# A change to a kernel

A Trainium2 kernel in raw Bass. Each change is traced through the code before it is run; then its result is given, and at the end why.

## The inputs

From the reference program:

~~~python
D_MODEL = 1024
BATCH = 1
SEQ = 512
DEPTH = 1
D_MIX = D_MODEL
ATTN_HEAD_DIM = 64
ATTN_HEADS = (D_MIX // 2) // ATTN_HEAD_DIM
ATTN_KV_HEADS = 2
ATTN_WIDTH = ATTN_HEADS * ATTN_HEAD_DIM
ATTN_KV_WIDTH = ATTN_KV_HEADS * ATTN_HEAD_DIM
WINDOW = 128
BLOCK = 128
ROPE_THETA = 10000.0
GLA_HEADS = 4
GLA_WIDTH = D_MIX - ATTN_WIDTH
GLA_DV = GLA_WIDTH // GLA_HEADS
GLA_DK = GLA_DV // 2
GLA_QK_WIDTH = GLA_HEADS * GLA_DK
GLA_GATE_RANK = 16
GLA_GATE_TAU = 16.0
GLA_CHUNK = 64
D_FF = 2816
PLE_DIM = 256
EPS = 1e-6
IN_SIZES = (ATTN_WIDTH, ATTN_KV_WIDTH, ATTN_KV_WIDTH,
            GLA_QK_WIDTH, GLA_QK_WIDTH, GLA_WIDTH, GLA_GATE_RANK, GLA_WIDTH)
D_IN = sum(IN_SIZES)
DEPTH_2 = 2
MEM_LEN = 256
BLOCK_Q = 128
CONV_W = 3
CONV_CH = D_MODEL // 2
DIFF_HEADS = 4
DIFF_HEAD_DIM = 64
DIFF_V_DIM = 2 * DIFF_HEAD_DIM
DIFF_QK = DIFF_HEADS * 2 * DIFF_HEAD_DIM
DIFF_WIDTH = DIFF_HEADS * DIFF_V_DIM
EVEN_IN = 3 * CONV_CH + 2 * DIFF_QK + DIFF_WIDTH
SB_HEADS = 16
def setup_inputs(seed=0):
    out = dict(first_inputs(seed))
    for name, value in second_inputs(seed + 1).items():
        if name != "x":
            out[name + "_2"] = value
    return out
def setup_inputs(seed=0):
    import zlib
    import numpy as np
    out = dict(_drawn_inputs(seed))
    spreads = {}
    factors = {'q_norm': 8.0,
     'k_norm': 7.386,
     'attn_sinks': 8.0,
     'ple_gate_norm': 4.704,
     'norm_xattn_2': 8.0,
     'norm_mem_2': 8.0,
     'norm_ffn_2': 3.997,
     'even_q_gain_2': 7.149,
     'even_k_gain_2': 7.4,
     'even_subln_2': 6.174,
     'x_q_gain_2': 8.0,
     'x_k_gain_2': 8.0}
    for name, (base, spread) in spreads.items():
        noise = np.random.default_rng([zlib.crc32(name.encode()), seed]).standard_normal(out[name].shape)
        drawn = base * np.exp(spread * noise) if base else spread * noise
        out[name] = __import__('jax').numpy.asarray(drawn.astype(out[name].dtype))
    for name, factor in factors.items():
        out[name] = (out[name] * factor).astype(out[name].dtype)
    return out
~~~

## The kernel

This version passes the check below. Parts that the changes do not touch are left out, as marked.

~~~python
from contextlib import ExitStack
import concourse.bass as bass
import numpy as np
from concourse import mybir
P = 128
SEQ = 512
D = 1024
KT = D // P
DFF = 2816
FT = DFF // P
EPS = 1e-6
NEG = -1e30
TILES = 16
SLAB = TILES * P
NB = SEQ // P
# ... lines 16 to 50 left out
SLIDE_ITEMS = [(t, b) for t in range(4) for b in range(NB)]
DIFF_ITEMS = [(h, b) for h in range(4) for b in range(NB)]
CROSS_ITEMS = [(h, half) for h in range(4) for half in range(2)]
# ... lines 54 to 58 left out
CROSS_BESIDE = [("keys", 1), ("values", 1), ("keys", 2), ("keys", 3), ("half", 2), ("half", 2), ("half", 3), ("half", 3)]
# ... lines 60 to 64 left out
LEVELS = 7
# ... lines 66 to 75 left out
MASKED = 4
# ... lines 77 to 95 left out
    def done(self, sem):
        k = sem.name
        self.n[k] = self.n.get(k, 0) + 1
        self.eng.wait_ge(sem, self.i * self.per.get(k, 0) + self.n[k])
# ... lines 100 to 107 left out
def build(nc, wstream, gains, conv_w, lam_in, base, rope, later, gla_masks, alibi, gate_up,
          x_in, p_in, mem_in, out):
    ctx = ExitStack()
    with ctx:
        def sb(name, shape, dt=FP32, scope=ctx):
            return scope.enter_context(nc.sbuf_tensor(name, shape, dt))
# ... lines 114 to 134 left out
        sq = sb("sq", [P, 2, SEQ])
# ... lines 136 to 140 left out
            od_hi_even = sb("od_hi_even", [P, 2, FAR], FP32R, s)
        sums = sb("sums", [P, SEQ])
        tmp = sb("tmp", [P, SEQ])
        ident_r = sb("ident_r", [P, P], FP32R)
        neg_sinks = sb("neg_sinks", [P, 8])
        def gcol(name, k=0, n=1):
            return g_sb[:, GAIN[name] + k:GAIN[name] + k + n]
        with ExitStack() as s:
            h_hi = sb("h_hi", [P, 8, SEQ], FP32R, s)
            h_lo = sb("h_lo", [P, 8, SEQ], FP32R, s)
            sil = sb("sil", [P, 2, SEQ], FP32, s)
            with ExitStack() as t:
                conv_buf = sb("conv_buf", [P, 2, SEQ], FP32, t)
                u_buf = sb("u_buf", [P, 2, SEQ], FP32, t)
                cw = sb("cw", [P, FT, 2, 3], FP32, t)
                pl_p = sb("pl_p", [P, 2, SEQ], FP32, t)
            pl_e = sb("pl_e", [P, KT, SEQ], FP32, s)
            pl_hi = sb("pl_hi", [P, 2, SEQ], FP32R, s)
            pl_lo = sb("pl_lo", [P, 2, SEQ], FP32R, s)
        with ExitStack() as s:
            m1_gq = sb("m1_gq", [P, 2, SEQ], FP32, s)
            m1_gk = sb("m1_gk", [P, 2, SEQ], FP32, s)
            m1_gv = sb("m1_gv", [P, NB, SEQ], FP32, s)
            m1_gog = sb("m1_gog", [P, 4, SEQ], FP32, s)
            m1_b = sb("m1_b", [P, 2, SEQ], FP32, s)
            m1_q = sb("m1_q", [P, 4, SEQ], FP32, s)
            m1_la = sb("m1_la", [P, 2, SEQ], FP32, s)
            gl_end = sb("gl_end", [P, 2, NB], FP32, s)
# ... lines 169 to 185 stand in the diff
            ev_y = sb("ev_y", [P, 4, SEQ], FP32, s)
            ev_q = sb("ev_q", [P, 4, SEQ], FP32, s)
            ev_k = sb("ev_k", [P, 4, SEQ], FP32, s)
            ev_v = sb("ev_v", [P, NB, SEQ], FP32, s)
            ev_c = sb("ev_c", [P, 2, SEQ], FP32, s)
            ev_s = sb("ev_s", [P, 3, 2, SEQ], FP32, s)
            ev_pt = sb("ev_pt", [P, 2, SEQ], FP32, s)
            ev_bias = sb("ev_bias", [P, 4, SEQ], FP32R, s)
            ev_lam = sb("ev_lam", [P, 4, 64], FP32, s)
        with ExitStack() as s:
            cr_q = sb("cr_q", [P, KT, SEQ], FP32, s)
            with ExitStack() as t:
                cr_m = sb("cr_m", [P, KT, MEM], FP32, t)
            cr_s = sb("cr_s", [P, 2, 2, MEM], FP32, s)
            cr_pt = sb("cr_pt", [P, 2, 4 * P], FP32, s)
            cr_k = sb("cr_k", [P, KT, MEM], FP32, s)
            cr_mhi = sb("cr_mhi", [P, KT, MEM], FP32R, s)
            cr_mlo = sb("cr_mlo", [P, KT, MEM], FP32R, s)
            cr_v = sb("cr_v", [P, 2, D], FP32, s)
        with ExitStack() as s:
            od_q = sb("od_q", [P, KT, SEQ], FP32, s)
            od_k = sb("od_k", [P, KT, SEQ], FP32, s)
            od_v = sb("od_v", [P, NB, D], FP32, s)
            od_mask = sb("od_mask", [P, 3, P], FP32, s)
            od_later = sb("od_later", [P, 3, P], FP32R, s)
            od_a = sb("od_a", [P, 2, TRI], FP32, s)
        ps = ctx.enter_context(nc.psum_tensor("ps", [P, 8, SEQ], FP32))
        w_landed = [sem(f"w_landed{i}") for i in range(2)]
# ... lines 214 to 243 left out
        v_step = sem("v_step")
# ... lines 245 to 262 left out
        gl_x_ready = sem("gl_x_ready")
        gl_kend_ready = sem("gl_kend_ready")
        gl_c_ready = sem("gl_c_ready")
        gl_qk_ready = sem("gl_qk_ready")
        gl_p_ready = sem("gl_p_ready")
        gl_a_ready = sem("gl_a_ready")
        gl_kt_ready = sem("gl_kt_ready")
        gl_kn_ready = sem("gl_kn_ready")
# ... lines 271 to 292 left out
        a_made = sem("a_made")
        stick_ready = sem("stick_ready")
        o_read = sem("o_read")
        aux = {k: sem("landed_" + k) for k in
               ["m1_c", "gup", "gl_mask", "p", "bias", "lam", "mem0", "mem1", "taps0", "taps1", "od_mask"]}
        out_written = sem("out_written")
        SS = 4
        JOB_BANKS = [4, 7]
        def pair_of(c):
            if AT_MIX1 + MIX1_FIRST <= c < AT_MIX1 + MIX1_FIRST + 2:
                return 0
            if AT_MIX1 + MIX1_SLABS <= c < AT_MIX1 + MIX1_SLABS + DOWN:
                return [5, 0, 2, 5][c - AT_MIX1 - MIX1_SLABS]
            if AT_EVEN + EVEN_FIRST <= c < AT_EVEN + EVEN_SLABS:
                return 2
            if c == AT_EVEN + EVEN_SLABS:
                return 6
            return 2 * (c % 2)
        def acc(c, j):
            return ps[:, pair_of(c) + j, :]
        def acc_rows(c):
            b = pair_of(c)
            return ps[:, b:b + 2, :].rearrange("p b (r n) -> p (b r) n", r=2)
        def scores_of(it, j, w):
            return ps[:, 4 + 2 * (it % 2) + j, 0:w]
        def piece_of_slab(tile, q):
            n = KT // PIECES * P
            return tile.rearrange("p (j q n) -> p j q n", j=2, q=PIECES, n=n)[:, :, q, :]
# ... lines 321 to 326 stand in the diff
            return m1_c[:, 0:2 * SEQ].rearrange("p (t n) -> p t n", t=2)
        def keys_bank(at):
            return 2 * (at % 2)
        rs_emb = rs[:, 0, :]
        def emb_bank(o):
            b = pair_of(AT_EMB)
            return ps[:, [b, b + 1, 5, 6, 7][o % 5], :]
        def query_bank(job):
            return 6 + job % 2
        def unit_bank(u):
            return [4, 6, pair_of(AT_ODD + ODD_SLABS - 2)][u]
        def unit_z(u):
            return ps[:, unit_bank(u):unit_bank(u) + 2, 0:UNIT_COLUMNS[u]]
        def stick_bank(t):
            return pair_of(AT_ODD + ODD_SLABS - 1) + t % 2
        def unit_parts(t, u):
            at, w = UNIT_AT[u], UNIT_COLUMNS[u]
            if u == 0 and t % 2 == 0:
                tiles = (od_s_even, od_hi_even, od_lo_even)
            else:
                tiles = (od_s, od_hi, od_lo)
            return [tile[:, :, at:at + w] for tile in tiles]
        def head_sums():
            return ps[:, 4:6, 256:512]
        def spread(ap, n):
            return ap.unsqueeze(1).to_broadcast([ap.shape[0], n, ap.shape[1]])
        block = ctx.enter_context(nc.Block())
        @block.sync
# ... lines 355 to 388 left out
        def _(pe):
            n = {"op": 0, "h": 0, "sq": 0, "job": 0, "rot": 0, "it": 0, "xsq": 0, "norm": 0, "pair": 0}
# ... lines 391 to 395 left out
            def to_features(c, off=0, hi=op_hi, lo=op_lo, kt=KT, cols=SEQ, wait=None, last=False,
# ... lines 397 to 399 left out
                for k in range(kt):
# ... lines 401 to 407 left out
                    for j in range(2):
                        o, w = acc(c, j)[:, 0:cols], slice((j * kt + k) * P, (j * kt + k + 1) * P)
# ... lines 410 to 427 left out
            def sum_squares(tiles, mat=ones, cols=SEQ, bank=None):
# ... lines 429 to 431 left out
                for k in range(tiles):
                    pe.wait_ge(sq_ready, n["sq"] + 1)
                    mm_(ps[:, bank, 0:cols], mat, sq[:, n["sq"] % 2, 0:cols],
                        start=(k == 0), stop=(k == tiles - 1)).then_inc(sq_summed, 1)
                    n["sq"] += 1
# ... lines 437 to 451 left out
            def sum_pair():
# ... lines 453 to 455 left out
                mm_(ps[:, query_bank(n["job"]), :], ones, sq[:, n["sq"] % 2, :], start=True, stop=True
                    ).then_inc(sq_summed, 2)
                n["sq"] += 2
                n["job"] += 1
            def by_halves(c, kt, half, hi=h_hi, lo=h_lo, last=False):
                start_slab(c)
                for j in range(2):
                    for k in range(kt):
                        o, w = acc(c, j), slice((j * kt + k) * P, (j * kt + k + 1) * P)
# ... lines 465 to 469 left out
                    mm.then_inc(slab_done if j else half, 1)
            def embeddings(c):
                start_slab(c)
                pe.wait_ge(p_cut, 2)
                for o in range(KT):
                    if o >= 5:
                        pe.wait_ge(emb_kept, o - 4)
                    for k in range(2):
                        w = slice((o * 2 + k) * P, (o * 2 + k + 1) * P)
# ... lines 479 to 482 left out
            def mlp(at, emb=False):
                def up(c, off=0, wait=None, pieces=False):
                    to_features(c, off, wait=wait, pieces=pieces)
                def down(c, size, off, h, emb=False):
                    for d in range(DOWN):
                        if c + d == SLABS - 1:
                            by_halves(c + d, size, half_done)
                        else:
                            to_features(c + d, off, h_hi, h_lo, size, wait=(h_ready, h) if d == 0 else None)
# ... lines 492 to 515 left out
            def quarter_features(c, q, halves_first=False):
# ... lines 517 to 519 left out
                for k in range(KT // 2 * upper, KT // 2 * (upper + 1)):
                    w = slice((j * KT + k) * P, (j * KT + k + 1) * P)
# ... lines 522 to 528 left out
            def eighth_features(c, e):
# ... lines 530 to 532 left out
                for k in range(2 * (e % 4), 2 * (e % 4) + 2):
                    w = slice((j * KT + k) * P, (j * KT + k + 1) * P)
# ... lines 535 to 553 left out
            def attention(slabs, items, score_parts, p_blocks, outputs, turn_banks, between, scored=None):
                i0, N, T = n["it"], len(items), len(turn_banks)
                pe.wait_ge(rs_used, n["job"])
                for i in range(N + 3):
                    if i < N:
# ... lines 559 to 562 left out
                        parts = score_parts(i, *items[i])
                        for o, l, r, _ in parts:
                            mm_(o, l, r, start=True, stop=False, skip_group_check=True)
                        for o, _, _, bias in parts:
# ... lines 567 to 618 left out
            def slide_scores(i, t, b):
                lo = max(b - 1, 0) * P
                w = (b + 1) * P - lo
                return [(ps[:, 4 + 2 * (i % 2) + j, 0:w], m1_q[64 * j:64 * j + 64, t, b * P:(b + 1) * P],
                         m1_k[64 * j:64 * j + 64, lo:(b + 1) * P], m1_band[:, 2 * P - w:2 * P]) for j in range(2)]
            def slide_between(i):
                if i < len(SLIDE_ITEMS):
                    eighth_positions(AT_MIX1 + MIX1_FIRST + i // 8, i % 8)
                else:
                    eighth_features(AT_MIX1 + MIX1_FIRST + i // 8, i % 8)
            def slide_blocks(it, t, b):
                return [m1_s[:, it % 3, j, a * P:(a + 1) * P] for j in range(2) for a in range(2 if b else 1)]
            def slide_out(it, t, b):
                w = 2 if b else 1
                if b == 0 and t >= 1:
                    pe.wait_ge(slide_copied, t)
                for a in range(w):
                    for j in range(2):
                        mm = mm_(ps[64 * j:64 * j + 64, 3, b * P:(b + 1) * P],
                                 m1_v[:, b - w + 1 + a, 64 * j:64 * j + 64],
                                 m1_pt[:, it % 2, (j * w + a) * P:(j * w + a + 1) * P],
                                 start=(a == 0), stop=(a == w - 1))
                mm.then_inc(pv_ready, 1)
            pe.wait_ge(rot_read, n["rot"])
            pe.wait_ge(z_ready, 2)
            pe.wait_ge(ident_ready, 1)
            pe.wait_ge(band_ready, 1)
            attention(AT_MIX1 + MIX1_FIRST, SLIDE_ITEMS, slide_scores, slide_blocks, slide_out, [2],
                      slide_between)
# ... lines 648 to 654 stand in the diff
                    if 0 < l <= MASKED:
                        pe.wait_ge(gl_a_ready, 2 * (l - 1) + bp + 1)
                    elif l > MASKED:
                        pe.wait_ge(gl_c_ready, 2 * (l - 1 - MASKED) + bp + 1)
                    elif bp:
                        pe.wait_ge(gl_s_ready, NB - 1)
                    for b in range(2):
                        for t in range(2):
                            for j in range(2):
                                o = (2 * b + t) * P
                                at = slice((2 * bp + b) * P, (2 * bp + b + 1) * P)
                                mm = mm_(ps[:, 4 + 2 * bp + j, o:o + P], k[64 * j:64 * j + 64, t, at],
                                         q[64 * j:64 * j + 64, t, at], start=True, stop=True)
                    mm.then_inc(gl_p_ready, 1)
                for e in beside:
                    gl_fill(e)
            def gl_fill(e):
                eighth_features(AT_MIX1 + MIX1_FIRST + e // 8, e % 8)
            pe.wait_ge(gl_kend_ready, 1)
            for t in range(2):
                for b in range(NB - 1):
                    mm = nc.tensor.transpose(ps[:, 4 + t, b * P:(b + 1) * P], k_to_end()[:, t, b * P:(b + 1) * P], ident)
            mm.then_inc(gl_kt_ready, 1)
            gl_fill(19)
            pe.wait_ge(gl_kn_ready, 2)
            for b in range(NB - 1):
                for t in range(2):
# ... lines 682 to 688 stand in the diff
            gl_products(0, [21])
            for l in range(1, LEVELS + 1):
                gl_products(l, GL_FILL.get(l, []))
            pe.wait_ge(acc_free, AT_MIX1 + MIX1_SLABS + 2)
            for b in range(1, NB):
                for t in range(2):
                    for j in range(2):
                        h = 2 * t + j
                        mm_(ps[:, h, b * P:(b + 1) * P], gl_state[64 * j:64 * j + 64, b - 1, t, :],
                            rs[64 * j:64 * j + 64, t, b * P:(b + 1) * P], start=(b == 1), stop=False,
                            skip_group_check=True)
            for bp in range(2):
                pe.wait_ge(gl_c_ready, 2 * (LEVELS - MASKED) + bp + 1)
                for j in range(2):
                    for b in range(2):
                        for t in range(2):
                            h, blk = 2 * t + j, 2 * bp + b
                            mm = mm_(ps[:, h, blk * P:(blk + 1) * P], m1_gv[:, blk, h * P:(h + 1) * P],
                                     gl_a[:, bp, 4 * j + 2 * b + t, :], start=False, stop=(blk == NB - 1),
                                     skip_group_check=True)
            mm.then_inc(gl_o_ready, 1)
            def half_features(c, upper):
                for k in range(KT // 2 * upper, KT // 2 * (upper + 1)):
                    if not upper and c == AT_MIX1 + MIX1_SLABS:
                        if k:
                            sum_squares(1)
                        pe.wait_ge(op_ready, n["op"] + k + 1)
                    if upper:
                        pe.wait_ge(op_ready, n["op"] + k + 1)
                    for j in range(2):
                        o, w = acc(c, j), slice((j * KT + k) * P, (j * KT + k + 1) * P)
# ... lines 720 to 770 left out
            def out_tile(c, k, first=False, last=False):
                pe.wait_ge(op_ready, n["op"] + DIFF_OPERANDS.index(k) + 1)
                for j in range(2):
                    o, w = acc(c, j), slice((j * KT + k) * P, (j * KT + k + 1) * P)
# ... lines 775 to 779 left out
            def head_sum(h):
                pe.wait_ge(sq_ready, n["sq"] + 1)
                for j in range(2):
                    mm = mm_(head_sums()[:, j, :], ones, sq[:, n["sq"] % 2, j * 256:(j + 1) * 256],
                             start=True, stop=True, skip_group_check=True)
                mm.then_inc(sq_summed, 1)
                n["sq"] += 1
# ... lines 787 to 825 left out
            def cross(at, layer):
# ... lines 827 to 829 left out
                def project_keys(h):
# ... lines 831 to 836 left out
                    for k in range(KT):
                        if h == 0:
                            pe.wait_ge(mem_ready, KT * layer + k + 1)
                        for j in range(2):
                            o, w = ps[:, keys, j * MEM:(j + 1) * MEM], slice((j * KT + k) * P, (j * KT + k + 1) * P)
# ... lines 842 to 867 left out
                def out_part(j, tiles):
                    c = at + CROSS_SLABS
                    for k in tiles:
                        pe.wait_ge(op_ready, n["op"] + k + 1)
                        w = slice((j * KT + k) * P, (j * KT + k + 1) * P)
# ... lines 873 to 889 left out
                for i in range(N + 2):
                    if i < N:
                        h, half = CROSS_ITEMS[i]
                        if half == 0:
# ... lines 894 to 896 left out
                        for j in range(2):
                            at_q = slice((2 * half + j) * P, (2 * half + j + 1) * P)
# ... lines 899 to 926 left out
                    if i >= 2:
                        h, half = CROSS_ITEMS[i - 2]
# ... lines 929 to 932 left out
                        elif half == 0 and h >= 1:
# ... lines 934 to 936 left out
                        for d in range(2):
                            for a in range(2):
                                mm = mm_(ps[:, out_bank(h, d), half * 256:half * 256 + 256],
# ... lines 940 to 973 left out
            def stick_exponent(t, u):
                pe.wait_ge(softplus_cut, 3 * t + u + 1)
                for j in range(2):
                    for kb in UNITS[u]:
                        z = block_at(kb)[1]
                        for b in range(kb, NB):
# ... lines 980 to 986 left out
            def stick_out(t):
                if t >= 2:
                    pe.wait_ge(o_read, t - 1)
                for kb in reversed(range(NB)):
# ... lines 991 to 993 left out
                    for j in range(2):
                        mm = mm_(ps[64 * j:64 * j + 64, stick_bank(t), kb * P:SEQ],
                                 od_v[:, kb, (2 * t + j) * 64:(2 * t + j + 1) * 64], od_a[:, j, at:at + w],
                                 start=(kb == NB - 1), stop=(kb == 0), skip_group_check=True)
# ... lines 998 to 1022 left out
        def _(act):
            done = Signals(act).done
            n = {"sq": 0, "job": 0, "tile": 0, "it": 0, "h": 0, "conv": 0, "summed": 0, "xsq": 0, "norm": 0,
                 "used": 0}
            f_ = nc.scalar.activation
            def high(c, off=0, half=0):
                if c >= SLABS:
                    return
                act.wait_ge(w_landed[c % 2], 16 * half + 16 * (c // 2))
# ... lines 1032 to 1035 left out
                f_(w_hi[:, c % 4, :], w_raw[:, c % 2, :], ACT.Copy).then_inc(w_hi_ready, 1)
# ... lines 1037 to 1040 left out
            def square(src):
                if n["sq"] >= 2:
                    act.wait_ge(sq_summed, n["sq"] - 1)
                f_(sq[:, n["sq"] % 2, 0:src.shape[1]], src, ACT.Square).then_inc(sq_ready, 1)
                n["sq"] += 1
# ... lines 1046 to 1052 left out
            def inverse_rms(size, cols=SEQ, tiles=1, bank=None, src=None):
# ... lines 1054 to 1063 left out
                f_(o, src, ACT.Ln, bias=gcol("eps"), scale=1.0 / size).then_inc(a_step, 1)
                done(a_step)
                f_(o, o, ACT.Exp, scale=-0.5).then_inc(rs_ready, 1)
                n["job"] += 1
            def square_sum(src, to=sq):
                if n["xsq"] >= 2:
                    act.wait_ge(xsq_used, n["xsq"] - 1)
                f_(to[:, n["xsq"] % 2, 0:src.shape[1]], src, ACT.Square).then_inc(xsq_ready, 1)
                n["xsq"] += 1
            def norm_x(name, at, early):
                def high_part(k):
                    f_(op_hi[:, k, :], x[:, k, :], ACT.Copy, scale=gcol(name, k)).then_inc(op_hi_ready, 1)
# ... lines 1076 to 1104 left out
            def inverse_rms_x(row=rs_x, columns=rs_col[:, 0:NB]):
# ... lines 1106 to 1110 left out
                for dst, src in pairs:
                    f_(dst, src, ACT.Ln, bias=gcol("eps"), scale=1.0 / D).then_inc(a_step, 1)
                    done(a_step)
                for dst, _ in pairs:
                    ins = f_(dst, dst, ACT.Exp, scale=-0.5)
                ins.then_inc(rs_x_ready, 1)
            def mlp(at, conv=False, emb=False):
# ... lines 1118 to 1120 left out
                def finish_up(c, f, i):
                    if conv:
                        act.wait_ge(scaled_ready, 8 * i + (n["h"] + f + 1))
                        act.wait_ge(h_ready, 8 * i + (n["h"] + f))
                        for j in range(2):
# ... lines 1126 to 1128 left out
                            f_(conv_buf[:, j, :], u_buf[:, j, :], ACT.Copy, scale=tap).then_inc(tap_ready, 1)
                        act.wait_ge(conv_ready, 8 * i + (n["conv"] + f + 1))
                        f_(sil[:, c % 2, :], conv_buf[:, 0, :], ACT.Silu).then_inc(sil_ready, 1)
                    else:
                        act.wait_ge(scaled_ready, 8 * i + (n["h"] + f + 1))
                        f_(sil[:, c % 2, :], sil[:, c % 2, :], ACT.Silu).then_inc(sil_ready, 1)
# ... lines 1135 to 1148 left out
                if emb:
                    high(AT_EMB + 3)
                    for o in range(KT):
# ... lines 1152 to 1156 left out
                        if o < KT - 1:
                            f_(pl_e[:, o, :], emb_bank(o), ACT.Copy).then_inc(emb_kept, 1)
# ... lines 1159 to 1168 left out
            def memory_high(layer):
                act.wait_ge(aux[f"mem{layer}"], 16)
                for k in range(KT):
                    if layer == 0:
                        square_sum(cr_m[:, k, :], cr_k)
                    f_(cr_mhi[:, k, :], cr_m[:, k, :], ACT.Copy, scale=gcol(f"mem{layer}", k)
                       ).then_inc(mem_hi_ready, 1)
            def exponentials(it, s, width, sinks=None, ring=3):
                act.wait_ge(m_ready, it + 1)
                st = 10 * (it % 3)
                for j in range(2):
                    o = s[:, it % ring, j, 0:width]
                    ins = f_(o, scores_of(it, j, width), ACT.Exp, bias=stat[:, st + 2 + j:st + 3 + j], scale=0.125,
                             accum_out=stat[:, st + 4 + j:st + 5 + j])
                    if sinks is not None:
                        ins = f_(stat[:, st + 6 + j:st + 7 + j], gcol("sinks", sinks + j), ACT.Exp,
                                 bias=stat[:, st + 2 + j:st + 3 + j])
                ins.then_inc(e_ready, 1)
            def copy_turned(it, pt, width, banks):
# ... lines 1188 to 1190 left out
                f_(pt[:, it % 2, 0:width], ps[:, banks[it % len(banks)], 0:width], ACT.Copy
# ... lines 1192 to 1206 left out
            def high_piece(c, q):
                act.wait_ge(piece_landed[c][q], 16)
                f_(piece_of_slab(w_hi[:, c, :], q), piece_of_slab(w_raw[:, c, :], q), ACT.Copy
                   ).then_inc(piece_hi_ready if q < PIECES - 1 else w_hi_ready, 1)
            logs_and_exps()
            for q in range(PIECES):
# ... lines 1213 to 1216 left out
                for k in range(2 * q, 2 * q + 2):
                    f_(op_hi[:, k, :], x[:, k, :], ACT.Copy, scale=gcol("ffn1", k)).then_inc(op_hi_ready, 1)
# ... lines 1219 to 1224 left out
            f_(ident_r[:], ident, ACT.Copy).then_inc(ident_ready, 1)
# ... lines 1226 to 1234 left out
            f_(m1_band[:], m1_c[:, 2 * SEQ + P:M1C], ACT.Copy).then_inc(band_ready, 1)
# ... lines 1236 to 1244 left out
            high(c + 6)
            square_made(m1_k[:], c + 2)
            inverse_rms(64)
            high(c + 7)
            high(c + 8)
            act.wait_ge(z_ready, 2)
            sp = sq[:].rearrange("p a n -> p (a n)")
            f_(sp, m1_la[:].rearrange("p a n -> p (a n)"), ACT.Abs).then_inc(a_step, 1)
            done(a_step)
            f_(sp, sp, ACT.Exp, scale=-1.0).then_inc(a_step, 1)
            done(a_step)
            f_(sp, sp, ACT.Ln, bias=1.0).then_inc(soft_ready, 1)
            def slide_exps(it, i):
                t, b = SLIDE_ITEMS[i]
                exponentials(it, m1_s, 2 * P if b else P, sinks=2 * t)
            def to_start():
                f_(m1_la[:], m1_b[:], ACT.Exp)
                f_(gl_end[:], m1_b[:].rearrange("p t (b n) -> p t b n", n=P)[:, :, :, P - 1], ACT.Exp
                   ).then_inc(gl_x_ready, 1)
            def to_end(t):
                if t == 0:
                    act.wait_ge(gl_e_ready, 1)
                for b in range(NB):
                    at = slice(b * P, (b + 1) * P)
                    ins = f_(m1_la[:, t, at], m1_b[:, t, at], ACT.Exp, scale=-1.0,
                             bias=m1_b[:, t, (b + 1) * P - 1:(b + 1) * P])
                if t:
# ... lines 1272 to 1278 stand in the diff
                      c, {}, {16: lambda: high(c + 11)},
# ... lines 1280 to 1287 stand in the diff
                    act.wait_ge(gl_p_ready, 2 * l + bp + 1)
                    if l == MASKED:
                        act.wait_ge(gl_a_ready, 2 * (MASKED - 1) + bp + 1)
                    for j in range(0, P, 2 * half):
                        rows = slice(j // 32 * 32, j + half)
                        ins = f_(gl_a[rows, bp, :, j + half:j + 2 * half],
                                 gl_raw(bp)[rows, :, j + half:j + 2 * half], ACT.Copy)
                    ins.then_inc(gl_c_ready, 1)
            for l in range(2, LEVELS + 1):
                level_exp(l)
                if l > MASKED:
                    gl_cornered(l - 1)
            gl_cornered(LEVELS)
            act.wait_ge(acc_free, AT_MIX1 + MIX1_SLABS + 2)
            f_(m1_gog[:], m1_gog[:], ACT.Silu).then_inc(silu_ready, 1)
            logs_and_exps()
            act.wait_ge(gl_o_ready, 1)
            square(ps[:, 0, :])
            for h in range(4):
                if h < 3:
                    square(ps[:, h + 1, :])
                inverse_rms(P)
            for d in range(-1, DOWN - 1):
                high(AT_MIX1 + MIX1_SLABS + d + 3)
            norm_x("ffn2", AT_MLP2, False)
            load("p", pl_p[:].rearrange("p a n -> p (a n)"), p_in)
            mlp(AT_MLP2, emb=True)
            norm_x("ple_gate", AT_PLE, True)
# ... lines 1316 to 1318 left out
            def gate(k):
# ... lines 1320 to 1323 left out
                f_(pl_g[:, k % 2, :], pl_g[:, k % 2, :], ACT.Sigmoid).then_inc(gated, 1)
# ... lines 1325 to 1329 left out
            def mixer_high(k):
                f_(op_hi[:, k, :], x[:, k, :], ACT.Copy, scale=gcol("mix0", k)).then_inc(op_hi_ready, 1)
# ... lines 1332 to 1357 left out
            for h in range(4):
                ins = f_(ev_bias[:, h, :], ev_s[:, h // 2, h % 2, :], ACT.Copy)
# ... lines 1360 to 1368 left out
            f_(stat[:, 32:34], stat[:, 32:34], ACT.Exp).then_inc(lam_exps, 1)
# ... lines 1370 to 1390 left out
            inverse_rms_x(rs_mem, rs_col[:, NB:NB + 2])
            def cross(at, layer):
# ... lines 1393 to 1412 left out
                for i in range(N + 1):
                    if i < N:
# ... lines 1415 to 1417 left out
                        for j in range(2):
                            ins = f_(cr_s[:, it % 2, j, :], ps[:, 4 + i % 2, j * MEM:(j + 1) * MEM], ACT.Exp,
# ... lines 1420 to 1442 left out
            for d in range(12):
# ... lines 1444 to 1446 left out
                elif d == 6:
                    act.wait_ge(aux["od_mask"], 16)
                    f_(od_later[:], od_mask[:], ACT.Copy).then_inc(later_ready, 1)
            def soft(t, u):
                buf, _, _ = unit_parts(t, u)
                act.wait_ge(z_done, 3 * t + u + 1)
                f_(buf, unit_z(u), ACT.Exp).then_inc(a_step, 1)
                done(a_step)
                f_(buf, buf, ACT.Ln, bias=1.0).then_inc(sp_ready, 1)
            def weights(t, u):
                act.wait_ge(arg_ready, 3 * t + u + 1)
                f_(od_a[:, :, UNIT_AT[u]:UNIT_AT[u] + UNIT_COLUMNS[u]], unit_z(u), ACT.Exp).then_inc(a_made, 1)
# ... lines 1459 to 1480 left out
        def _(dve):
# ... lines 1482 to 1511 left out
            def add_squares(k, cols=SEQ, made=sq):
# ... lines 1513 to 1547 left out
            def onto_x(c, d, off=0, half=1.0):
                dve.wait_ge(slab_done, off + (c + 1))
                for j in range(2):
                    ins = v.scalar_tensor_tensor(x[:, 2 * d + j, :], acc(c, j), half, x[:, 2 * d + j, :],
# ... lines 1552 to 1572 left out
            def keep_rows(c, dst, cols=256):
                dve.wait_ge(slab_done, c + 1)
                v.tensor_tensor(dst, acc_rows(c)[:, :, 0:cols], rs_rows(NB, cols), ALU.mult).then_inc(acc_free, 1)
                done(acc_free)
            def low(c, off=0):
                if c >= SLABS:
                    return
                dve.wait_ge(w_hi_ready, off + (c + 1))
                v.tensor_tensor(w_lo[:, c % 4, :], w_raw[:, c % 2, :], w_hi[:, c % 4, :].bitcast(FP32),
                                ALU.subtract).then_inc(w_ready, 1)
            def update_and_norm(c, name, scale=1.0, early=False, first=0, beside=None):
                for d in range(DOWN - 1):
                    onto_x(c + d, d, 0, scale)
                    if d >= first:
                        low(c + d + 3)
# ... lines 1588 to 1602 left out
            def mlp(at, name, conv=False, scale=0.5, emb=False):
# ... lines 1604 to 1637 left out
                low(at + 2)
                low(at + 3)
# ... lines 1640 to 1643 left out
                with dve.Fori(0, 2) as i:
                    mine.enter(i, per)
                    for f in range(1, 8):
                        up(at + f, f, i)
                        low(at + f + 3, 12 * i)
                    for d in range(DOWN):
                        onto_x(at + 8 + d, d, 12 * i, scale)
                        low(at + 8 + d + 3, 12 * i)
                    up(at + 12, 8, i)
                    low(at + 12 + 3, 12 * i)
                mine.leave(2)
                for f in range(1, GROUPS[2]):
                    up(at + 24 + f, 16 + f, 0)
                    low(at + 24 + f + 3)
                n["h"] += FT
                n["taps"] += 2 * FT if conv else 0
                if emb:
# ... lines 1661 to 1664 left out
                    low(AT_EMB + 3)
# ... lines 1666 to 1710 left out
            def attention(N, maxs, probs, outs, c, between, ends, beside={}, outs_first=False):
                i0 = n["it"]
                for i in range(N + 4):
                    if i >= 4 and outs_first:
# ... lines 1715 to 1719 left out
                    if i >= 4 and not outs_first:
                        outs(i0 + i - 4, i - 4)
                    if i - 1 in ends:
                        low(c + ends[i - 1] + 3)
# ... lines 1724 to 1751 left out
            low(c + 2)
# ... lines 1753 to 1765 left out
            low(c + 3)
            keep(c + 1, [m1_q[:, 2, :], m1_q[:, 3, :]])
            low(c + 4)
# ... lines 1769 to 1771 left out
            low(c + 5)
# ... lines 1773 to 1778 left out
            v.tensor_tensor(m1_v[:], acc_rows(c + 3)[:, :, 0:P], rs_rows(NB, P), ALU.mult).then_inc(v_step, 1)
            done(v_step)
            v.tensor_tensor(m1_gv[:, :, 0:P], acc_rows(c + 3)[:, :, P:2 * P], rs_rows(NB, P),
                            ALU.mult).then_inc(acc_free, 1)
            done(acc_free)
            for t in range(2, 4):
                rotated(m1_q[:, t, :])
            low(c + 6)
            head_norm([m1_k[:]], [gcol("k")])
            keep(c + 4, [m1_gq[:, 0, :], m1_gq[:, 1, :]], scale=64 ** -0.5)
            rotated(m1_k[:])
            low(c + 7)
            dve.wait_ge(gate_ready, 1)
            for t in range(2):
                v.tensor_scalar(m1_la[:, t, :], ps[:, 6 + t, :], gcol("gate_b", t), None,
                                ALU.add).then_inc(z_ready, 1)
                done(z_ready)
            v.tensor_scalar(neg_sinks[:], gcol("sinks", 0, 8), -1.0, None, ALU.mult).then_inc(v_step, 1)
            done(v_step)
            def keep_values(k):
                if k == 0:
                    keep_rows(c + 6, m1_gv[:, :, P:3 * P])
                else:
                    keep_rows(c + 7, m1_gv[:, :, 3 * P:4 * P], cols=P)
            def slide_out(it, i):
                t, b = SLIDE_ITEMS[i]
                if b == NB - 1:
                    dve.wait_ge(pv_ready, it + 1)
                    v.tensor_copy(m1_q[:, t, :], ps[:, 3, :]).then_inc(slide_copied, 1)
# ... lines 1808 to 1813 stand in the diff
                v.scalar_tensor_tensor(e_flat, e_flat, 0.0, sq[:].rearrange("p a n -> p (a n)"),
                                       ALU.min, ALU.subtract).then_inc(v_step, 1)
                done(v_step)
                v.tensor_scalar(e_flat, e_flat, 1.0 / 16.0, None, ALU.mult).then_inc(v_step, 1)
                done(v_step)
            def running_sums(t):
                for b in range(NB):
                    at = slice(b * P, (b + 1) * P)
                    v.tensor_tensor_scan(m1_b[:, t, at], ones, m1_la[:, t, at], 0.0, ALU.mult, ALU.add
                                         ).then_inc(v_step, 1)
                    done(v_step)
            def from_start():
                dve.wait_ge(gl_x_ready, 1)
                v.tensor_tensor(rs[:], m1_gq[:], m1_la[:], ALU.mult).then_inc(gl_e_ready, 1)
                done(gl_e_ready)
# ... lines 1829 to 1835 stand in the diff
                v.tensor_tensor(ee[:, :, half:size], bb[:, :, half:size], mid, ALU.subtract).then_inc(gl_e_ready, 1)
                done(gl_e_ready)
            def from_end():
                dve.wait_ge(gl_x_ready, 2)
                v.tensor_tensor(k_to_end(), m1_gk[:], m1_la[:], ALU.mult).then_inc(gl_kend_ready, 1)
                done(gl_kend_ready)
# ... lines 1842 to 1867 stand in the diff
                    if l == 0:
                        ins = v.tensor_tensor(gl_a[:, bp, :, :], gl_raw(bp), spread(ident, 8), ALU.mult)
                    else:
                        ins = v.copy_predicated(gl_a[:, bp, :, :], spread(level_mask(l), 8), gl_raw(bp))
                    ins.then_inc(gl_a_ready, 1)
                    done(gl_a_ready)
            def gl_states():
                dve.wait_ge(gl_u_ready, 1)
                v.tensor_copy(gl_state[:, 0, :, :], ps[:, 6:8, 0:P]).then_inc(gl_s_ready, 1)
                done(gl_s_ready)
                for b in range(2, NB):
                    for t in range(2):
                        ins = v.scalar_tensor_tensor(gl_state[:, b - 1, t, :], gl_state[:, b - 2, t, :],
                                                     gl_end[:, t, b - 1:b], ps[:, 6 + t, (b - 1) * P:b * P],
                                                     ALU.mult, ALU.add)
                        if t:
                            ins.then_inc(gl_s_ready, 1)
                            done(gl_s_ready)
# ... lines 1886 to 1903 stand in the diff
                operand(t, m1_q[:, t, :])
            dve.wait_ge(silu_ready, 1)
            dve.wait_ge(gl_o_ready, 1)
            for h in range(4):
                apply(tmp[:], ps[:, h, :], gcol("gla_out"))
                v.tensor_tensor(tmp[:], tmp[:], m1_gog[:, h, :], ALU.mult).then_inc(v_step, 1)
                done(v_step)
                operand(4 + h, tmp[:])
            low(c + 12)
            update_and_norm(AT_MIX1 + MIX1_SLABS, "ffn2")
            dve.wait_ge(aux["p"], 16)
            for k in range(2):
                cut(pl_p[:, k, :], pl_hi[:, k, :], pl_lo[:, k, :], p_cut)
            def scale_embedding(tiles):
                for k in tiles:
                    v.scalar_tensor_tensor(pl_e[:, k, :], pl_e[:, k, :], gcol("ple", k), rs_emb, ALU.mult,
                                           ALU.mult).then_inc(v_step, 1)
                    done(v_step)
            def beside_down(d):
                if d == 1:
                    use_rs_x()
                    dve.wait_ge(emb_kept, KT - 1)
                    scale_embedding(range(4, KT))
            mlp(AT_MLP2, "ple_gate", emb=True)
            low(AT_PLE + 2)
            use_rs_x()
            low(AT_PLE + 3)
            def gate(k):
# ... lines 1932 to 1945 left out
            for d in range(DOWN - 1):
# ... lines 1947 to 1952 left out
                if d < DOWN - 2:
                    low(AT_PLE + 4 + d)
# ... lines 1955 to 1967 left out
            low(AT_EVEN + 2)
# ... lines 1969 to 2004 left out
            for d in range(5):
# ... lines 2006 to 2012 left out
                low(c + d + 3)
            keep_rows(c + 5, ev_v[:, :, 256:512])
            low(c + 8)
# ... lines 2016 to 2037 left out
            def diff_out(it, i):
                h, b = DIFF_ITEMS[i]
                if b == NB - 1:
# ... lines 2041 to 2060 left out
            attention(len(DIFF_ITEMS),
# ... lines 2062 to 2066 left out
                      outs_first=True)
            low(AT_EVEN + EVEN_SLABS + 2)
# ... lines 2069 to 2072 left out
            def cross(at, layer):
# ... lines 2074 to 2079 left out
                def keep_values(h):
                    c = at + VALUE_SLABS[h]
                    dve.wait_ge(slab_done, c + 1)
                    v.tensor_tensor(cr_v[:, :, h * 256:(h + 1) * 256],
                                    ps[:, 2 - keys_bank(at), :].rearrange("p (a n) -> p a n", a=2),
                                    rs_rows(2, 256, NB), ALU.mult).then_inc(acc_free, 1)
# ... lines 2086 to 2089 left out
                def add_pair(h):
                    at_sq = SQUARES_BEFORE_CROSS[layer] + 2 * h + 2
                    a, b = sq[:, at_sq % 2, :], sq[:, 1 - at_sq % 2, :]
# ... lines 2093 to 2097 left out
                low(at + 2)
# ... lines 2099 to 2102 left out
                low(at + 3)
                use_rs_x()
                low(at + 4)
                low(at + 5)
                for h in range(4):
# ... lines 2108 to 2113 left out
                    low(at + QUERY_SLABS[h] + 4)
                i0, N = n["it"], len(CROSS_ITEMS)
                for i in range(N + 3):
# ... lines 2117 to 2151 left out
                    if i - 1 in CROSS_ENDS:
                        low(at + CROSS_ENDS[i - 1] + 4)
# ... lines 2154 to 2158 left out
            low(AT_ODD + 2)
            use_rs_x()
            for d in range(4):
                keep(AT_ODD + d, [od_q[:, 2 * d, :], od_q[:, 2 * d + 1, :]], scale=0.125)
                low(AT_ODD + d + 3)
            for d in range(4):
                keep(AT_ODD + 4 + d, [od_k[:, 2 * d, :], od_k[:, 2 * d + 1, :]])
                low(AT_ODD + d + 7)
# ... lines 2167 to 2179 left out
            for d in range(4):
                if d == 3:
                    low(AT_ODD + 14)
                    softplus(0, 0)
                keep_rows(AT_ODD + 8 + d, od_v[:, :, d * 256:(d + 1) * 256])
                if d < 3:
                    low(AT_ODD + d + 11)
# ... lines 2187 to 2211 left out
def _pair(a, b):
    s = np.zeros((P, SLAB), a.dtype)
    flat = np.concatenate([a.reshape(P, -1), b.reshape(P, -1)], axis=1)
    s[:, :flat.shape[1]] = flat
# ... lines 2216 to 2227 left out
def _mlp(up_a, up_b, down):
# ... lines 2229 to 2231 left out
    for size in GROUPS:
        out += [_pair(a[f + i], b[f + i]) for i in range(size)]
        rows = down[f * P:(f + size) * P]
        out += _features(rows)
        f += size
# ... lines 2237 to 2239 left out
def _shape_constants():
# ... lines 2241 to 2254 left out
    for l in range(1, MASKED):
        size, half = 1 << l, 1 << (l - 1)
        gla.append((i // size == j // size) & (i % size < half) & (j % size >= half))
    gla = np.concatenate(gla, axis=1).astype(np.uint8).view(f)
    dist = np.arange(P)[:, None] + (NB - 1) * P - np.arange(SEQ)[None, :]
# ... lines 2260 to 2346 left out
~~~

## The check

Each version is built for the chip and then run in the instruction-level simulator with its race detector on. The run must end, and the outputs must be finite and agree with the reference within bounds. A version can fail by a data race, a semaphore race, a deadlock, NaN or inf, wrong values, a read of memory that it has not written, or a refusal by the build. The simulator fills memory that was never written with NaN and refuses most reads of bytes that still belong to an earlier tile.

## Change 1, to the kernel above

~~~diff
--- before.py
+++ after.py
@@ -169,17 +169,18 @@
             with ExitStack() as t:
                 m1_gup = sb("m1_gup", [16, 2, P], FP32, t)
                 m1_k = sb("m1_k", [P, SEQ], FP32, t)
+                m1_band = sb("m1_band", [P, 2 * P], FP32R, t)
                 m1_v = sb("m1_v", [P, NB, P], FP32, t)
-                m1_band = sb("m1_band", [P, 2 * P], FP32R, t)
                 m1_s = sb("m1_s", [P, 3, 2, 2 * P], FP32, t)
                 m1_pt = sb("m1_pt", [P, 2, 4 * P], FP32, t)
                 m1_c = sb("m1_c", [P, M1C], FP32, t)
             with ExitStack() as t:
-                gl_mask = sb("gl_mask", [P, (MASKED - 1) * P // 4], FP32, t)
-                gl_state = sb("gl_state", [P, NB - 1, 2, P], FP32, t)
                 gl_q = sb("gl_q", [P, 2, SEQ], FP32, t)
                 gl_k = sb("gl_k", [P, 2, SEQ], FP32, t)
+                gl_state = sb("gl_state", [P, NB - 1, 2, P], FP32, t)
                 gl_a = sb("gl_a", [P, 2, 8, P], FP32, t)
+                gl_pad = sb("gl_pad", [P, 2 * P], FP32, t)
+                gl_mask = sb("gl_mask", [P, (MASKED - 1) * P // 4], FP32, t)
         with ExitStack() as s:
             pl_g = sb("pl_g", [P, 2, SEQ], FP32, s)
         with ExitStack() as s:
@@ -321,6 +322,10 @@
         def level_mask(l):
             m = gl_mask[:].bitcast(mybir.dt.uint8)
             return m[:, (l - 1) * P:l * P]
+        def gl_decay(l):
+            return m1_la if l % 2 else sq
+        def gl_turned(t, n):
+            return gl_k[:, t, n]
         def gl_raw(bp):
             return ps[:, 4 + 2 * bp:6 + 2 * bp, :].rearrange("p c (a n) -> p (c a) n", n=P)
         def k_to_end():
@@ -648,7 +653,7 @@
             pe.wait_ge(slide_copied, 4)
             pe.wait_ge(e_ready, n["it"])
             def gl_products(l, beside):
-                q, k = (m1_gq, m1_gk) if l == 0 else (gl_q, gl_k)
+                q, k = [(m1_gq, m1_gk), (gl_q, m1_la)][l] if l <= 1 else (gl_q, gl_k)
                 if l > 0:
                     pe.wait_ge(gl_qk_ready, l)
                 for bp in range(2):
@@ -682,7 +687,8 @@
                     for j in range(2):
                         h = 2 * t + j
                         mm = mm_(ps[64 * j:64 * j + 64, 6 + t, b * P:(b + 1) * P],
-                                 sq[:, t, b * P + 64 * j:b * P + 64 * j + 64], m1_gv[:, b, h * P:(h + 1) * P],
+                                 gl_turned(t, slice(b * P + 64 * j, b * P + 64 * j + 64)),
+                                 m1_gv[:, b, h * P:(h + 1) * P],
                                  start=True, stop=True)
             mm.then_inc(gl_u_ready, 1)
             gl_fill(20)
@@ -1272,7 +1278,7 @@
                     ins.then_inc(gl_x_ready, 1)
             def level_exp(l):
                 act.wait_ge(gl_e_ready, l + 1)
-                f_(m1_la[:], m1_la[:], ACT.Exp).then_inc(gl_x_ready, 1)
+                f_(gl_decay(l)[:], gl_decay(l)[:], ACT.Exp).then_inc(gl_x_ready, 1)
             load("gl_mask", gl_mask[:], gla_masks)
             attention(len(SLIDE_ITEMS), slide_exps,
                       lambda it, i: copy_turned(it, m1_pt, 4 * P if SLIDE_ITEMS[i][1] else 2 * P, [2]),
@@ -1280,8 +1286,10 @@
                       {4: to_start, 6: lambda: to_end(0), 7: lambda: to_end(1), 9: lambda: high(c + 9),
                               11: lambda: high(c + 10), 13: lambda: level_exp(1)})
             act.wait_ge(gl_kt_ready, 1)
+            f_(gl_k[:, :, (NB - 1) * P:SEQ], m1_gk[:, :, (NB - 1) * P:SEQ], ACT.Copy)
             for t in range(2):
-                f_(sq[:, t, 0:(NB - 1) * P], ps[:, 4 + t, 0:(NB - 1) * P], ACT.Copy).then_inc(gl_kn_ready, 1)
+                f_(gl_turned(t, slice(0, (NB - 1) * P)), ps[:, 4 + t, 0:(NB - 1) * P], ACT.Copy
+                   ).then_inc(gl_kn_ready, 1)
             def gl_cornered(l):
                 half = 1 << (l - 1)
                 for bp in range(2):
@@ -1808,6 +1816,8 @@
                     done(slide_copied)
             b_flat = m1_b[:].rearrange("p a n -> p (a n)")
             e_flat = m1_la[:].rearrange("p a n -> p (a n)")
+            def flat(tile):
+                return tile[:].rearrange("p a n -> p (a n)")
             def log_decays():
                 dve.wait_ge(z_ready, 2)
                 dve.wait_ge(soft_ready, 1)
@@ -1829,7 +1839,7 @@
             def gl_decays(l):
                 half, size = 1 << (l - 1), 1 << l
                 bb = b_flat.rearrange("p (a n) -> p a n", n=size)
-                ee = e_flat.rearrange("p (a n) -> p a n", n=size)
+                ee = flat(gl_decay(l)).rearrange("p (a n) -> p a n", n=size)
                 mid = bb[:, :, half - 1:half].to_broadcast([P, 2 * SEQ // size, half])
                 v.tensor_tensor(ee[:, :, 0:half], mid, bb[:, :, 0:half], ALU.subtract).then_inc(v_step, 1)
                 done(v_step)
@@ -1842,26 +1852,26 @@
             log_decays()
             running_sums(0)
             keep(c + 5, [m1_gk[:, 0, :], m1_gk[:, 1, :]])
+            def gl_scaled(l):
+                half, size = 1 << (l - 1), 1 << l
+                parts = lambda t: flat(t).rearrange("p (a n) -> p a n", n=size)
+                a, b, to = (0, size, m1_la) if l == 1 else (half, half, gl_k)
+                dve.wait_ge(gl_x_ready, l + 2)
+                if l > 1:
+                    dve.wait_ge(gl_p_ready, 2 * l)
+                v.tensor_tensor(parts(gl_q)[:, :, a:size], parts(m1_gq)[:, :, a:size],
+                                parts(gl_decay(l))[:, :, a:size], ALU.mult).then_inc(v_step, 1)
+                done(v_step)
+                v.tensor_tensor(parts(to)[:, :, 0:b], parts(m1_gk)[:, :, 0:b], parts(gl_decay(l))[:, :, 0:b],
+                                ALU.mult).then_inc(gl_qk_ready, 1)
+                done(gl_qk_ready)
             attention(len(SLIDE_ITEMS),
                       lambda it, i: maxima(it, 2 * P if SLIDE_ITEMS[i][1] else P, 2 * SLIDE_ITEMS[i][0]),
                       lambda it, i: probabilities(it, m1_s, 2 * P if SLIDE_ITEMS[i][1] else P, sinks=True),
                       slide_out, c, None, {},
                       {0: lambda: running_sums(1), 4: from_start, 5: lambda: low(c + 8), 7: lambda: keep_values(0),
                        9: from_end, 10: lambda: gl_decays(1), 12: lambda: low(c + 9), 15: lambda: keep_values(1),
-                       16: lambda: low(c + 10), 17: lambda: low(c + 11)}, outs_first=True)
-            def gl_scaled(l):
-                half, size = 1 << (l - 1), 1 << l
-                parts = lambda t: t[:].rearrange("p a n -> p (a n)").rearrange("p (a n) -> p a n", n=size)
-                a, b = (0, size) if l == 1 else (half, half)
-                dve.wait_ge(gl_x_ready, l + 2)
-                if l > 1:
-                    dve.wait_ge(gl_p_ready, 2 * l)
-                v.tensor_tensor(parts(gl_q)[:, :, a:size], parts(m1_gq)[:, :, a:size], parts(m1_la)[:, :, a:size],
-                                ALU.mult).then_inc(v_step, 1)
-                done(v_step)
-                v.tensor_tensor(parts(gl_k)[:, :, 0:b], parts(m1_gk)[:, :, 0:b], parts(m1_la)[:, :, 0:b],
-                                ALU.mult).then_inc(gl_qk_ready, 1)
-                done(gl_qk_ready)
+                       16: lambda: low(c + 10), 17: lambda: low(c + 11), 18: lambda: gl_scaled(1)}, outs_first=True)
             def gl_masked(l):
                 for bp in range(2):
                     dve.wait_ge(gl_p_ready, 2 * l + bp + 1)
@@ -1886,18 +1896,17 @@
                         else:
                             ins.then_inc(v_step, 1)
                             done(v_step)
-            gl_scaled(1)
             gl_decays(2)
             gl_states()
             dve.wait_ge(aux["gl_mask"], 16)
             gl_masked(0)
             for l in range(2, LEVELS + 1):
-                if l > 2:
-                    gl_decays(l)
                 if l - 1 < MASKED:
                     gl_masked(l - 1)
                 gl_scaled(l)
-                if l == 3:
+                if l < LEVELS:
+                    gl_decays(l + 1)
+                if l == 5:
                     keep(c + 8, [m1_gog[:, 0, :], m1_gog[:, 1, :]])
             keep(c + 9, [m1_gog[:, 2, :], m1_gog[:, 3, :]])
             for t in range(4):
~~~

### Trace

1. Hunks in order.
- Allocation: `m1_band` moves before `m1_v`. The second scope becomes `gl_q`, `gl_k`, `gl_state`, `gl_a`, `gl_pad`, `gl_mask`. Both scopes reuse the same bytes.
- New helpers: `gl_decay(l)` is `m1_la` for odd l and `sq` for even l; `gl_turned` is `gl_k`.
- PE `gl_products`: level 1 reads `(gl_q, m1_la)`.
- PE state matmuls read `gl_k` instead of `sq`.
- ACT `level_exp` works in place on `gl_decay(l)`.
- ACT after `gl_kt_ready`: a new copy of `m1_gk` columns 384:512 into `gl_k`; the turned keys go to `gl_k`.
- DVE: `flat`; `gl_decays` writes `gl_decay(l)`.
- DVE `gl_scaled(1)` moves into the attention hook 18 and writes `m1_la`.
- DVE level loop: `gl_decays(l + 1)` follows `gl_scaled(l)`; `keep(c + 8)` moves from l == 3 to l == 5.

2. Aliasing, in bytes from the scope base. First scope: `m1_gup` 0–1024, `m1_k` 1024–3072, `m1_band` 3072–4096, `m1_v` 4096–6144, `m1_s` 6144–12288, `m1_pt` 12288–16384, `m1_c` from 16384. Second scope: `gl_q` 0–4096, `gl_k` 4096–8192, `gl_state` 8192–11264, `gl_a` 11264–19456, `gl_pad` 19456–20480, `gl_mask` 20480–20864. Before the change `gl_mask` lay at 0–384.

3. Is `gl_mask` loaded onto live bytes? ACT runs `load("gl_mask", gl_mask[:], gla_masks)` before its attention, while `m1_c` is live. The offset inside `m1_c` is 20480 − 16384 = 4096 bytes, so columns 1024–1120. `k_to_end()` is `m1_c[:, 0:2 * SEQ]`, columns 0–1024, and the band source is `m1_c[:, 2 * SEQ + P:M1C]`, from 1152. The mask sits in columns 1024–1152, a 128-wide block between them whose readers are left out. If PE reads it, PE does so before its scores. ACT reaches the load after `act.wait_ge(z_ready, 2)`, and `z_ready` follows `rotated(m1_k[:])` on DVE. Rotation use is therefore finished by then. The body of `load` is left out.

4. Does `gl_scaled(1)` at hook 18 overwrite `m1_k` and `m1_band` too early? It writes `gl_q` whole (a = 0), bytes 0–4096. N = 16. PE last reads these tiles in the scores of item 15 (`slide_scores`, bias `m1_band`). DVE's loop runs to i = 19, with `outs(i - 4)` first. At i = 18, `slide_out` handles item 14, (t=3, b=2), which waits on nothing. The `maxima` and `probabilities` of item 15 read or depend on its scores; their waits are left out. With outputs at lag 4, both run at smaller lags, so `maxima` of item 15 comes before hook 18 and orders the write after PE's last read.

5. Hook 18 waits `gl_x_ready >= 3`. The increments are `to_start` 1, `to_end(1)` 2, and `level_exp(1)` 3 at ACT hook 13, which needs `gl_e_ready >= 2` from `gl_decays(1)` at DVE hook 10. No cycle forms. The second instruction computes `m1_la = m1_gk * m1_la` with fully identical output and input, and it follows `done(v_step)` of the first reader. PE reads `m1_la` after `gl_qk_ready >= 1`.

6. Turned keys in `gl_k` (4096–8192, over `m1_v` and `m1_s[:, 0]`). ACT waits `gl_kt_ready`, raised by PE's last transpose, which comes after `pe.wait_ge(slide_copied, 4)`. That increment follows `pv_ready` of item 15, so PE's reads of `m1_v` and `m1_s`, and DVE's earlier fenced writes, precede. The new copy has no increment of its own. Its columns 384:512 are disjoint from the 0:384 of the next two copies, which raise `gl_kn_ready` afterwards on the same FIFO queue. `m1_gk` was written by `keep(c + 5)` before `from_end`, and so before `gl_kend_ready`.

7. Are all `gl_k` bytes defined for level 2? `gl_scaled(2)` writes columns 0:2 of every 4; PE reads all columns. The others hold turned keys (0:384) or the copy (384:512): finite, and written under the name `gl_k`. A score for key i and query j uses only column i of k. `level_mask` keeps `i % size < half`, and `gl_cornered` copies only the kept corner plus rows below j + half, exactly as for the stale columns before. At half = 16 and j = 32 the rows are 32:48, so only first-half keys are copied. The stale columns never reach `gl_a`.

8. `gl_scaled(2)` overwriting the turned keys: it waits `gl_p_ready >= 4`, from level 1 products issued after the state matmuls. The Trainium skill, "TensorE: Matmul & The Clock Gate", states that matmuls start and end in program order. `gl_states` also waited `gl_u_ready` earlier. Closed.

9. `sq` as decay buffer. `gl_decays(2)` follows DVE's attention. The last earlier use of `sq` is `log_decays`, which waited `soft_ready`. ACT's `level_exp(2)` waits `gl_e_ready >= 3`. The counts are from_start 1, decays(1) 2, decays(2) 3, and decays(l) gives l + 1, matching the wait. `gl_decays(4)` rewrites `sq` after `gl_scaled(3)`, well after `gl_scaled(2)` read it and fenced with `done(gl_qk_ready)`. The last DVE read is `gl_scaled(6)`. ACT's later `square(ps[:, 0, :])` waits `gl_o_ready`, which PE raises after `gl_qk_ready >= 7`. Ordered.

10. `m1_la` at level 3. `gl_decays(3)` follows `gl_scaled(2)`, whose wait `gl_p_ready >= 4` covers both halves of level 1, the PE readers of `m1_la`. Levels 5 and 7 have only DVE readers before them. ACT's in-place exp of level l precedes `gl_scaled(l)` through `gl_x_ready >= l + 2`, and the rewrite at l + 2 follows it.

11. Deadlock trace. ACT order: exp2, exp3, exp4, exp5, cornered(4), exp6, cornered(5), exp7, cornered(6), cornered(7).
- l = 2: DVE runs masked(0), masked(1) (needs p 3, 4; PE needs `gl_a_ready` 1, 2, already given), scaled(2), decays(3).
- l = 5: scaled(5) needs x >= 7 and p >= 10. exp5 needs decays(5), issued after scaled(4). Level 4 products need `gl_a_ready` 7, 8 from masked(3) at l = 4.
- Level 5 products need `gl_c_ready` 1, 2 from cornered(4), which follows exp5 and p 9, 10.
- l = 7: scaled(7) needs x >= 9. exp7 follows cornered(5), which needs p 11, 12 and decays(7), issued at l = 6. All are reachable.

12. The moved `keep(c + 8)` now comes after scaled(5) and decays(6). It waits for the slab's `slab_done`, which came earlier than this even in the old position. The risk is a PE fill of slab c + 9 or later that needs its `acc_free` before level 4 products, since scaled(5) waits on those. Slab c + 9 uses the other bank pair (`2 * (c % 2)`), last freed by `keep_values(1)` for c + 7. The final `acc_free` wait comes after level 7. `GL_FILL` and the slab-start waits are left out; the printed lines show no cycle.

13. `gl_state` and `gl_a` over `m1_s`, `m1_pt` and `m1_c[:, 0:768]`. `gl_states` waits `gl_u_ready` and `gl_masked(0)` waits `gl_p_ready`. Both come after PE's attention and after the transposes of `k_to_end()`. Space grows by about 1 KiB in a scope that ends at 20864, inside `m1_c`, which extends past 16384 + 4608 = 20992.

14. Weighing. No printed line gives an unordered pair, an unwritten read or a cycle. The riskiest new access is the hook-18 write of `gl_q` over `m1_k` and `m1_band`, ordered by DVE's wait for item 15's scores. Next is the `gl_mask` load into columns 1024–1120 of `m1_c`, after `act.wait_ge(z_ready, 2)`. Both rest partly on left-out lines, so a race remains possible. The version is expected to pass.

Verdict before the run: it passes the check (chance of passing: 70 in 100).

### Result

The version passed the check. It also gave the right result on a Trainium2 chip.

## Why change 1 passed

A near version read memory that it had not written, or went out of bounds:

~~~text
RuntimeError: Attempt to read data for sbuf tensor gl_k (id: 56) accessed memory that's potentially conflicting with
  - m1_v (line 113, 
~~~

From that version to this one:

~~~diff
--- before.py
+++ after.py
@@ -1287,4 +1287,5 @@
                               11: lambda: high(c + 10), 13: lambda: level_exp(1)})
             act.wait_ge(gl_kt_ready, 1)
+            f_(gl_k[:, :, (NB - 1) * P:SEQ], m1_gk[:, :, (NB - 1) * P:SEQ], ACT.Copy)
             for t in range(2):
                 f_(gl_turned(t, slice(0, (NB - 1) * P)), ps[:, 4 + t, 0:(NB - 1) * P], ACT.Copy
~~~

The weak place is level 2 of `gl_products`, where PE reads `k[64 * j:64 * j + 64, t, at]` from `gl_k` in whole 128-column blocks. The deciding rule is the check's: most reads of bytes that still belong to an earlier tile are refused; the message confirms it for this one.

Before the change, `gl_scaled(1)` had `(0, size)` and wrote all of `gl_k`. Now level 1 writes `m1_la`, the turned keys fill only columns 0:384, and `gl_scaled(2)` writes columns 0:2 of every 4. In columns 384:512 the other two of every four are written before level 2 only by `f_(gl_k[:, :, (NB - 1) * P:SEQ], m1_gk[:, :, (NB - 1) * P:SEQ], ACT.Copy)`.

The near version lacks that line. For t = 0 those columns are bytes 5632–6144 of the scope, inside `m1_v` (4096–6144), the tile the message names. The reader is likely the level 2 matmul at bp = 1, b = 1, t = 0; the message names no instruction.

The copy follows `act.wait_ge(gl_kt_ready, 1)` and precedes the copies that raise `gl_kn_ready`. The Trainium skill, "PSUM — Partial Sum Buffer", states that ScalarE's queue is strict FIFO. The near version on a chip: not run.

The trace in hindsight. Step 7 decided it: the new copy defines `gl_k` columns 384:512 before level 2. Step 14 did not rank that read among the riskiest.

Step 7 is false in "The stale columns never reach `gl_a`". At level 4 (half = 8, j = 16) `gl_cornered` copies rows 0:24 into columns 24:32, including stale rows 14:16. Level 5 (j = 0) overwrites rows 0:16, columns 16:32.

Steps 3, 4 and 12 rested on left-out lines. Step 12's "last freed by `keep_values(1)`" was a guess; the first branch of `pair_of` likely gives c + 7 bank 0.

The pass settles, for the check, the `gl_mask` load, the hook-18 write of `gl_q` and the moved `keep(c + 8)`.

To carry over. When a change redirects the one instruction that wrote a tile in full, and the tile lies over an earlier scope's bytes, list the columns each remaining writer covers. Compare them with the first whole-block read, even where a mask or later copy discards the result.
